# A change to a kernel

A Trainium2 kernel in Tile. Each change is traced through the code before it is run; then its result is given, and at the end why.

## The inputs

From the reference program:

~~~python
D_MODEL = 1024
BATCH = 1
SEQ = 256
DEPTH = 2
CHUNK = 64
HEAD_DIM = 64
N_SELF_HEADS = 12
N_DIFF_HEADS = 6
N_MEM_HEADS = 4
N_MEM = 256
SELF_WIDTH = N_SELF_HEADS * HEAD_DIM
MEM_WIDTH = N_MEM_HEADS * HEAD_DIM
IN_WIDTH = 3 * SELF_WIDTH + MEM_WIDTH
LEFT_CHUNKS = 8
BAND = (LEFT_CHUNKS + 1) * CHUNK
REL_CLIP = 128
N_REL = 2 * REL_CLIP + 1
Q_BLOCK = 128
D_FF = 2816
ROPE_THETA = 10000.0
EPS = 1e-6
NEG_INF = -1e30
N_MIXERS = 2
N_A_LAYERS = (DEPTH + 1) // 2
N_B_LAYERS = DEPTH // 2
DEPTH_2 = 1
N_MIXERS_2 = 3
N_LAYERS_A = len(range(0, DEPTH_2, N_MIXERS_2))
N_LAYERS_B = len(range(1, DEPTH_2, N_MIXERS_2))
N_LAYERS_C = len(range(2, DEPTH_2, N_MIXERS_2))
DEEPNORM_ALPHA = (2.0 * DEPTH_2) ** 0.25
DEEPNORM_BETA = (8.0 * DEPTH_2) ** -0.25
LN_EPS = 1e-5
A_HEADS = 8
A_HEAD_DIM = D_MODEL // A_HEADS
MOBA_BLOCK = 256
MOBA_TOPK = 3
MOBA_Q_CHUNK = 16
REL_BUCKETS = 32
REL_MAX_DIST = 128
B_GROUPS = 8
B_WIDTH = 2 * D_MODEL
B_CHUNK = 128
C_HEADS = 4
C_CHUNK = 64
def setup_inputs(seed=0):
    out = dict(first_inputs(seed))
    for name, value in second_inputs(seed + 1).items():
        if name != "x":
            out[name + "_2"] = value
    return out
def setup_inputs(seed=0):
    import zlib
    import numpy as np
    out = dict(_drawn_inputs(seed))
    spreads = {}
    factors = {'mem_norm': 6.696,
     'mem_q_norm': 8.0,
     'mem_k_norm': 8.0,
     'a_q_norm': 4.641,
     'a_k_norm': 6.18,
     'b_q_norm': 2.953,
     'b_k_norm': 2.827,
     'b_lambda_k1': 2.8,
     'b_lambda_k2': 2.752,
     'b_subln': 3.146,
     'moe_b_router_2': 2.833,
     'moe_b_gate_up_2': 8.0,
     'moe_b_down_2': 8.0}
    for name, (base, spread) in spreads.items():
        noise = np.random.default_rng([zlib.crc32(name.encode()), seed]).standard_normal(out[name].shape)
        drawn = base * np.exp(spread * noise) if base else spread * noise
        out[name] = __import__('jax').numpy.asarray(drawn.astype(out[name].dtype))
    for name, factor in factors.items():
        out[name] = (out[name] * factor).astype(out[name].dtype)
    return out
~~~

## The kernel

This version passes the check below. Parts that the changes do not touch are left out, as marked.

~~~python
import math
from contextlib import ExitStack
import numpy as np
import concourse.bass as bass
import concourse.tile as tile
from concourse import mybir
from concourse.masks import make_identity
F32 = mybir.dt.float32
F32R = mybir.dt.float32r
BF16 = mybir.dt.bfloat16
I32 = mybir.dt.int32
U32 = mybir.dt.uint32
AF = mybir.ActivationFunctionType
ALU = mybir.AluOpType
AX = mybir.AxisListType
PSUM = bass.MemoryType.PSUM
P = 128
D = 1024
KD = D // P
T = 256
NT = T // P
FF = 2816
FG = 256
NFG = FF // FG
RING = 4
RINGS = {"early": 4, "more": 1, "xt": 2, "merge": 2, "ring": RING, "parts": 6, "moe": 2}
NE = 32
LEAD = 2
EG = 2
GATHERED = 4
SLOTS = 64
AWAY = 1000.0
ROOT = (256.0 / 3) ** 2
ALPHA = 2.0 ** 0.25
BEGIN = ("t00 x00 x01 x02 x03 t01 x04 x05 x06 x07 w00 w01 w02 w03 r0 w10 t10 x10 x11 x12 x13 "
         "w11 t11 x14 x15 x16 x17 w12 w13 r1")
ORDER = (
# ... lines 38 to 42 left out
class Net:
    def __init__(self, tc, a):
        self.tc, self.nc, self.a = tc, tc.nc, a
        self.uid = 0
    def setup(self, ctx):
        nc, a = self.nc, self.a
        pool = lambda name, bufs, **kw: ctx.enter_context(self.tc.tile_pool(name=name, bufs=bufs, **kw))
# ... lines 50 to 55 left out
        self.smalls = pool("smalls", 8)
# ... lines 57 to 59 left out
        self.ps_tr = pool("ps_tr", 2, space=PSUM)
# ... lines 61 to 70 left out
    def pool(self, name, bufs, **kw):
        return self.tc.tile_pool(name=self.nm(name), bufs=bufs, reuse_waits="tile", **kw)
    def one(self, shape, name, dt=F32):
        return self.t(self.const, shape, dt, name)
    def mix_consts(self):
        nc, a = self.nc, self.a
        self.hgains = self.one([P, 6], "hgains")
        nc.sync.dma_start(self.hgains, a["h_gain"])
        for i in (0, 1, 4):
            g = self.hgain(i)
            nc.vector.tensor_scalar_mul(g, g, 0.125)
        self.sgain = self.one([P, 1], "sgain")
        nc.sync.dma_start(self.sgain, a["sub_gain"])
        nc.vector.tensor_scalar_mul(self.sgain, self.sgain, 1.0 - (0.8 - 0.6 * math.exp(-0.3)))
    def nm(self, base):
        self.uid += 1
        return f"{base}_{self.uid}"
    def t(self, pool, shape, dt, tag, bufs=None):
        kw = {} if bufs is None else {"bufs": bufs}
        return pool.tile(shape, dt, tag=tag, name=self.nm(tag), **kw)
    def scr(self, cols=512):
        return self.t(self.scratch, [P, 512], F32, "s")[:, :cols]
    def small(self, cols=1, dt=F32):
        return self.t(self.smalls, [P, cols], dt, f"c{cols}", bufs=8)
    def dgain(self, i):
        return self.dgains[:, i * KD:(i + 1) * KD]
    def hgain(self, i):
        return self.hgains[:, i:i + 1]
    def pair(self, pool):
        both = self.t(pool, [P, 2, KD, P], F32R, "w")
        return both[:, 0], both[:, 1]
    def load(self, src, pieces=1):
        raw = self.t(self.ring, [P, 2048], F32, "w")
        n = 2048 // pieces
        for i in range(pieces):
            self.nc.sync.dma_start(raw[:, i * n:(i + 1) * n], src[:, i * n:(i + 1) * n])
        return raw
    def split_steps(self, raw, pool=None):
        pool = pool or self.parts
        hi = self.t(pool, [P, 2048], F32R, "hi")
        lo = self.t(pool, [P, 2048], F32R, "lo")
        shared = self.shared
        def piece(i):
            s = slice(i * 512, (i + 1) * 512)
            self.nc.scalar.activation(hi[:, s], raw[:, s], AF.Copy)
            engine = self.nc.gpsimd if shared and i == 2 else self.nc.vector
            engine.tensor_tensor(lo[:, s], raw[:, s], hi[:, s].bitcast(F32), op=ALU.subtract)
        return (hi, lo), [lambda i=i: piece(i) for i in range(4)]
    def split(self, raw, pool=None):
        parts, steps = self.split_steps(raw, pool)
        for step in steps:
            step()
        return parts
    def unit(self, src, pool=None):
        return self.split(self.load(src), pool)
    def mm3(self, out, lh, ll, rh, rl, start, stop):
        mm = self.nc.tensor.matmul
        mm(out, lh, rh, start=start, stop=False)
        mm(out, lh, rl, start=False, stop=False)
        mm(out, ll, rh, start=False, stop=stop)
    def half_product(self, ps, xT, w, half, js=range(4)):
        hi, lo = xT
        wh, wl = w
        for j in js:
            s = slice(j * 512, (j + 1) * 512)
            self.mm3(ps, hi[:, j], lo[:, j], wh[:, s], wl[:, s], half == j == 0, half == 1 and j == 3)
    def project(self, xT, units):
        ps = self.t(self.ps_mm, [P, 512], F32, "mm")
        for half in range(2):
            self.half_product(ps, [z[:, 4 * half:4 * half + 4] for z in xT], units[half], half)
        return ps
    def rsqrt_steps(self, v, cols=1, tag=None):
        nc = self.nc
        y = self.small(cols) if tag is None else self.t(self.smalls, [P, cols], F32, tag)
        t = self.small(cols)
        def square():
            if cols == 1:
                return [lambda: nc.vector.scalar_tensor_tensor(t, y, v, y, op0=ALU.mult, op1=ALU.mult)]
            return [lambda: nc.vector.tensor_mul(t, y, v), lambda: nc.vector.tensor_mul(t, t, y)]
        step = lambda out, a, c, b, op: lambda: nc.vector.scalar_tensor_tensor(out, a, c, b, op0=op, op1=ALU.mult)
        return y, [lambda: nc.vector.tensor_scalar(y.bitcast(I32), v.bitcast(I32), -0.5, float(0x5F3759DF - (1 << 31)),
                                                   op0=ALU.mult, op1=ALU.add),
                   *square(), step(y, t, 3.0, y, ALU.subtract),
                   *square(), step(t, t, 40.0 / 3, t, ALU.subtract), step(y, t, 80.0, y, ALU.add)]
    def rsqrt(self, v, cols=1, tag=None):
        y, steps = self.rsqrt_steps(v, cols, tag)
        for step in steps:
            step()
        return y
    def rstd(self, x, eps):
        nc = self.nc
        ss = self.small()
        v = self.small()
        junk = self.t(self.scratch, [P, D], BF16, "s")
        nc.scalar.activation(junk, x, AF.Square, accum_out=ss)
        nc.vector.tensor_scalar(v, ss, ROOT / D, ROOT * eps, op0=ALU.mult, op1=ALU.add)
        return self.rsqrt(v, 1, "rs")
    def parts_of(self, ps, hi, lo, gain):
        nc = self.nc
        if gain is None:
            nc.scalar.activation(hi, ps, AF.Copy)
            nc.vector.tensor_sub(lo, ps, hi.bitcast(F32))
            return
        for j in range(ps.shape[1]):
            nc.scalar.activation(hi[:, j], ps[:, j], AF.Copy, scale=gain[:, j:j + 1])
        for j in range(ps.shape[1]):
            nc.vector.scalar_tensor_tensor(lo[:, j], ps[:, j], gain[:, j:j + 1], hi[:, j].bitcast(F32),
                                           op0=ALU.mult, op1=ALU.subtract)
    def transposed(self, src, hi, lo, gain=None):
        for h in range(2):
            self.transposed_half(src, hi, lo, gain, h)
    def transposed_half(self, src, hi, lo, gain, h):
        ps = self.t(self.ps_tr, [P, 4, P], F32, "tr")
        for j in range(4):
            k = 4 * h + j
            self.nc.tensor.transpose(ps[:, j], src[:, k * P:(k + 1) * P], self.ident)
        sl = slice(4 * h, 4 * h + 4)
        self.parts_of(ps, hi[:, sl], lo[:, sl], None if gain is None else gain[:, sl])
# ... lines 189 to 192 left out
        def turn(t, h):
            ps[t, h] = self.t(self.ps_tr, [P, 4, P], F32, "tr")
            for j in range(4):
                k = 4 * h + j
                nc.tensor.transpose(ps[t, h][:, j], self.x[t][:, k * P:(k + 1) * P], self.ident)
        def chunk(t, k):
            hi, lo = (z[:, k] for z in xT[t])
            src, g = ps[t, k // 4][:, k % 4], gain[:, k:k + 1]
            nc.scalar.activation(hi, src, AF.Copy, scale=g)
            nc.vector.scalar_tensor_tensor(lo, src, g, hi.bitcast(F32), op0=ALU.mult, op1=ALU.subtract)
        def rstd(t):
            rs[t] = self.rstd(self.x[t], 1e-6)
# ... lines 205 to 213 left out
    def enter(self, t, gain):
        hi, lo = self.pair(self.xt)
        self.transposed(self.x[t], hi, lo, gain)
        return (hi, lo), None if gain is None else self.rstd(self.x[t], 1e-6)
    def ffn(self, ins, gu, dn, then, hooks={}):
        with self.pool("ffp", 4) as self.ffp, self.pool("dparts", 2) as self.dparts:
            return self.ffn_body(ins, gu, dn, then, hooks)
    def ffn_body(self, ins, gu, dn, then, hooks):
        nc = self.nc
        acc = [[self.t(self.ps_acc, [P, 512], F32, f"acc{t}{h}") for h in range(2)] for t in range(NT)]
        guw, dnw, act, actT = {}, {}, {}, {}
        def gate_up(g, t):
            xT, rs = ins[t]
            ps = self.project(xT, guw[g])
            si, av = self.scr(FG), self.scr(FG)
            nc.scalar.activation(si, ps[:, :FG], AF.Silu, scale=rs)
            nc.vector.scalar_tensor_tensor(av, ps[:, FG:], rs, si, op0=ALU.mult, op1=ALU.mult)
            act[g, t] = av
        def turn(g, t, pool=None):
            ps = self.t(self.ps_tr, [P, 4, P], F32, "tr")
            for j in range(2):
                nc.tensor.transpose(ps[:, j], act[g, t][:, j * P:(j + 1) * P], self.ident)
            if pool is None:
                hi, lo = (self.t(self.ffp, [P, 2, P], F32R, "a" + p) for p in "hl")
            else:
                both = self.t(pool, [P, 2, 2, P], F32R, "s")
                hi, lo = both[:, 0], both[:, 1]
            self.parts_of(ps[:, :2], hi, lo, None)
            actT[g, t] = hi, lo
        def down(g, t):
            hi, lo = actT[g, t]
            wh, wl = dnw[g]
            for h in range(2):
                for j in range(2):
                    s = slice(j * D + h * 512, j * D + (h + 1) * 512)
                    self.mm3(acc[t][h], hi[:, j], lo[:, j], wh[:, s], wl[:, s],
                             g == 0 and j == 0, g == NFG - 1 and j == 1)
        def leave(t):
            for h in range(2):
                xs = self.x[t][:, h * 512:(h + 1) * 512]
                nc.vector.scalar_tensor_tensor(xs, acc[t][h], 0.5, xs, op0=ALU.mult, op1=ALU.add)
# ... lines 255 to 283 left out
        def second():
            down(last, 1)
            leave(1)
            return then(1)
        return [first, second]
    def head_norm(self, raw, heads, dh, eps=1e-6, pool=False):
        nc = self.nc
        sq = self.scr(heads * dh).rearrange("p (h d) -> p h d", h=heads)
        nc.gpsimd.tensor_tensor(sq, raw, raw, op=ALU.mult)
        v = self.small(heads)
        nc.vector.tensor_reduce(v, sq, axis=AX.X, op=ALU.add)
        nc.vector.tensor_scalar(v, v, ROOT / dh, ROOT * eps, op0=ALU.mult, op1=ALU.add)
        r = self.rsqrt(v, heads)
        engine = nc.gpsimd if pool else nc.vector
        engine.tensor_tensor(raw, raw, r.unsqueeze(2).to_broadcast([P, heads, dh]), op=ALU.mult)
    def turn_heads(self, raw, n, outs):
        nc = self.nc
        ps = self.t(self.ps_tr, [P, 4, P], F32, "tr")
        for j in range(n):
            nc.tensor.transpose(ps[:, j], raw[:, j * P:(j + 1) * P], self.ident)
        for first, count, dest, scale in outs:
            nc.scalar.activation(dest, ps[:, first:first + count], AF.Copy, scale=scale)
    def scores(self, qT, kT, nk, dh):
        nc = self.nc
        sc = [self.t(self.ps_acc, [P, 2, 256], F32, f"acc0{s}") for s in range(2)]
        for p in range(2):
            for s in range(2):
                if dh == 64:
                    q, k = (z[s * 64:(s + 1) * 64, p] for z in (qT, kT))
                else:
                    q, k = qT[:, 2 * p + s], kT[:, 2 * p + s]
                nc.tensor.matmul(sc[s][:, p, :nk], q, k, start=True, stop=True)
        return sc
# ... lines 317 to 343 left out
    def turn_blocks(self, blocks, dest, vector):
        nc = self.nc
        ps = self.t(self.ps_tr, [P, 4, P], F32, "tr")
        for i, b in enumerate(blocks):
            nc.tensor.transpose(ps[:, i], b, self.ident)
        src = ps[:, :len(blocks)]
        if len(dest.shape) == 4:
            src = src.rearrange("p (a b) q -> p a b q", a=dest.shape[1])
        if vector:
            nc.vector.tensor_copy(dest, src)
        else:
            nc.scalar.activation(dest, src, AF.Copy)
    def turn_causal(self, e, t, heads, pT):
        for b in range(t + 1):
            self.turn_blocks([e[:, h, b * P:(b + 1) * P] for h in range(heads)], pT[:, :, t + b], b == 0)
    def weigh(self, pT, v, dh, o_hi, o_lo):
        nc = self.nc
        per = P // dh
# ... lines 362 to 372 left out
    def mem_enter(self, l):
        self.mem = []
        for t in range(NT):
            m = self.t(self.ffp, [P, D], F32, "mem", bufs=1)
            self.nc.sync.dma_start(m, self.a["mem"][t * P:(t + 1) * P])
            hi, lo = (self.t(self.ffp, [P, KD, P], F32R, f"mem{p}", bufs=2) for p in "hl")
            self.transposed(m, hi, lo, self.dgain(4 + l))
            self.mem.append(((hi, lo), self.rstd(m, 1e-6)))
# ... lines 381 to 407 left out
    def rope_tables(self):
        nc, a = self.nc, self.a
        S = self.scr
# ... lines 411 to 462 left out
    def merge_into(self, oT, w_out):
        self.oT, self.mps, self.mw, self.mu = oT, {}, w_out, {}
# ... lines 465 to 476 left out
    def mixer(self, l, ins, then):
        with self.pool("mix", 1) as self.mix, self.pool("att", 2) as self.att:
            return self.mixer_body(l, ins, then)
    def mixer_body(self, l, ins, then):
# ... lines 481 to 487 left out
        qT, kT, bias, pT, sums, w, raws, probs, outs = ({} for _ in range(9))
        w_in = a["w_in"][l]
        chunks = {0: 0, "m": 2, 1: 4, 2: 6}
        def dest(c):
            return [z[:, chunks[c]:chunks[c] + 2] for z in oT]
        def pj_mem_v(t):
            if t == 0:
                w["m"] = [self.unit(w_in[3, h]) for h in range(2)]
            xT, rs = ins[t]
            ps = self.project(xT, w["m"])
            raw = raws["m", t] = self.scr(256)
            nc.scalar.activation(raw, ps[:, :256], AF.Copy, scale=rs)
            nc.scalar.activation(v[:, t, :256], ps[:, 256:], AF.Copy, scale=rs)
            self.head_norm(raw.rearrange("p (h d) -> p h d", h=4), 4, 64)
        def pj_v(t):
            if t == 0:
                w["v"] = [self.unit(w_in[4, h]) for h in range(2)]
            xT, rs = ins[t]
            ps = self.project(xT, w["v"])
            nc.scalar.activation(v[:, t, 256:], ps, AF.Copy, scale=rs)
# ... lines 508 to 520 left out
        def turn(c, t):
            sl = slice(t * P, (t + 1) * P)
            if c == "m":
                self.turn_heads(raws[c, t], 2, [(0, 2, qmT[:, :, sl], self.hgain(l))])
                return
            if t == 0:
                qT[c] = self.t(self.mix, [P, 2, T], F32, "qT", bufs=2)
                kT[c] = self.t(self.mix, [P, 2, T], F32, "kT", bufs=2)
            gq, gk = (1.0, 1.0) if diff else (self.hgain(4), self.hgain(5))
            self.turn_heads(raws[c, t], 4, [(0, 2, qT[c][:, :, sl], gq), (2, 2, kT[c][:, :, sl], gk)])
# ... lines 531 to 589 left out
        def turn_out(c):
            ps = self.t(self.ps_tr, [P, 4, P], F32, "tr")
            for i in range(4):
                nc.tensor.transpose(ps[:, 2 * (i % 2) + i // 2], outs[c][:, i * P:(i + 1) * P], self.ident)
            ps = ps.rearrange("p (h t) q -> p h (t q)", t=NT)
            hi, lo = dest(c)
            nc.scalar.activation(hi, ps, AF.Copy, scale=self.sgain)
            nc.vector.scalar_tensor_tensor(lo, ps, self.sgain, hi.bitcast(F32), op0=ALU.mult, op1=ALU.subtract)
        def out_mem():
            ps = self.t(self.ps_acc, [P, 2, 256], F32, f"acc1{self.pv}")
            self.pv = 1 - self.pv
            for p in range(2):
                for s in range(2):
                    for b in range(2):
                        h = 2 * p + s
                        nc.tensor.matmul(ps[64 * s:64 * s + 64, p], self.vm[:, b, h * 64:(h + 1) * 64],
                                         pT["m"][p][:, s, b], start=b == 0, stop=b == 1)
            self.parts_of(ps, *dest("m"), None)
        def product(h, t):
            self.merge(h, t, range(4))
        def chunk(h, t, c):
            self.merge(h, t, (2 * c + 2, 2 * c + 3))
            if c == 2:
                xs = self.x[t][:, h * 512:(h + 1) * 512]
                nc.vector.tensor_add(xs, xs, self.mps[t, h])
        def enter(t):
            left.append(then(0) if t == 0 else lambda: then(1))
        def alone():
            self.shared = False
        left = []
# ... lines 620 to 688 left out
        def turn(c, t):
            g = c // 2
            sl = slice(t * P, (t + 1) * P)
            hs = slice(c % 2 * 2, c % 2 * 2 + 2)
            self.turn_heads(raws[c, t], 4, [(0, 2, qT[g][:, hs, sl], P ** -0.5), (2, 2, kT[g][:, hs, sl], 1.0)])
        def pj_v(c, t):
            if t == 0:
                w["v", c] = [self.unit(a["w_in2"][4 + c, h]) for h in range(2)]
            ps = self.project(ins[t][0], w["v", c])
            nc.scalar.activation(v[:, t, c * 512:(c + 1) * 512], ps, AF.Copy)
        def attend(c, t):
            nk = (t + 1) * P
            sc = self.scores(qT[c][:, :, t * P:(t + 1) * P], kT[c][:, :, :nk], nk, 128)
            probs[c, t], _ = self.softmax(sc, nk, lambda h: bias[c][h // 2][:, h % 2, 256 - nk:])
        def flip(c, t):
            if t == 0:
                pT[c] = self.t(self.att, [P, 4, 3, P], F32, "pT")
            self.turn_causal(probs[c, t], t, 4, pT[c])
        def out(c):
            both = self.t(self.keep, [P, 2, 4, T], F32R, "qk" if c else "oT")
            oT.append([both[:, 0], both[:, 1]])
            self.weigh(pT[c], lambda h, b: v[:, b, c * 512 + h * 128:c * 512 + (h + 1) * 128], 128, *oT[c])
# ... lines 711 to 739 left out
        def late():
            flip(1, 1)
            out(1)
        return late
    def moe_consts(self):
# ... lines 745 to 749 left out
        both = self.scr(2 * KD * NE).rearrange("p (i k n) -> p i k n", i=2, k=KD)
        b_r, rows = self.scr(NE), self.scr(2 * NE).rearrange("p (i n) -> p i n", i=2)
# ... lines 752 to 775 left out
        self.before = self.one([P, P], "before", BF16)
        nc.gpsimd.affine_select(self.before, self.ones, pattern=[[1, P]], compare_op=ALU.is_gt, fill=0.0,
                                base=0, channel_multiplier=-1)
    def land(self):
        nc = self.nc
        x = self.x
        half = [slice(h * 512, (h + 1) * 512) for h in range(2)]
        st = [self.t(self.smalls, [P, 2, 6], F32, "st", bufs=2) for t in range(NT)]
        mv = [self.t(self.smalls, [P, 2], F32, "mv", bufs=2) for t in range(NT)]
        less = [self.t(self.smalls, [P, 1], F32, "less", bufs=2) for t in range(NT)]
        r, steps, lg = {}, {}, {}
        def add(t, h):
            xs = x[t][:, half[h]]
            nc.vector.scalar_tensor_tensor(xs, xs, ALPHA, self.mps[t, h], op0=ALU.mult, op1=ALU.add)
            nc.vector.bn_stats(st[t][:, h], xs)
        def stats(t):
            nc.vector.bn_aggr(mv[t], st[t])
            v = self.small()
            nc.vector.tensor_scalar(v, mv[t][:, 1:2], ROOT, ROOT * 1e-5, op0=ALU.mult, op1=ALU.add)
            nc.vector.tensor_scalar_mul(less[t], mv[t][:, :1], -1.0)
            r[t], steps[t] = self.rsqrt_steps(v, 1, "rs")
        def step(t, n):
            for _ in range(n):
                steps[t].pop(0)()
        def norm(t, h):
            xs = x[t][:, half[h]]
            nc.vector.tensor_scalar(xs, xs, less[t], r[t], op0=ALU.add, op1=ALU.mult)
        def turned(t):
            xT = []
            for h in range(2):
                ps = self.t(self.ps_tr, [P, 4, P], F32, "tr")
                for j in range(4):
                    k = 4 * h + j
                    nc.tensor.transpose(ps[:, j], x[t][:, k * P:(k + 1) * P], self.ident)
                xh = self.scr().rearrange("p (k q) -> p k q", k=4)
                nc.scalar.activation(xh, ps, AF.Copy)
                xT.append(xh)
            return xT
        def product(t, xT):
            lg[t] = ps = self.t(self.ps_acc, [P, 4, P], F32, f"acc1{t}")
            for k in range(KD):
                nc.tensor.matmul(ps[:, 0, :NE], xT[k // 4][:, k % 4], self.w_r[:, k], start=k == 0, stop=k == KD - 1)
        with self.tc.manual_schedule(engines={mybir.EngineType.DVE, mybir.EngineType.Activation}):
# ... lines 819 to 834 left out
            step(1, len(steps[1]))
            route = [self.route(t, lg[t], less[t], r[t]) for t in range(NT)]
            def go(t, n):
                for _ in range(n):
                    next(route[t], None)
# ... lines 840 to 847 left out
            go(0, 1)
            hot = [self.one_hot(0, slice(0, EG))]
            banks = self.gather_banks()
            for k in range(GATHERED):
                if k == 2:
                    go(1, 5)
                self.gather_tile(0, k, hot[0], banks[k // 2][:, k % 2], k % 2 == 0, False)
            hot.append(self.one_hot(1, slice(0, EG)))
        return hot, banks
    def route(self, t, ps, less, r):
        nc = self.nc
        lg = self.one([P, NE], f"logit{t}")
        nc.vector.scalar_tensor_tensor(lg, self.gain_r, less, ps[:, 0, :NE], op0=ALU.mult, op1=ALU.add)
        yield
        nc.vector.scalar_tensor_tensor(lg, lg, r, self.bias_r, op0=ALU.mult, op1=ALU.add)
        yield
        top = self.one([P, 8], f"top{t}")
        ix = self.small(8, U32)
        ixf = self.small(8)
        nc.vector.max(top, lg)
        yield
        nc.vector.max_index(ix, top, lg)
        yield
        nc.vector.tensor_copy(ixf, ix)
        sel = self.small(NE)
        yield
        nc.vector.tensor_scalar(sel, self.ids, ixf[:, 0:1], None, op0=ALU.is_equal)
        for j in range(1, 3):
            yield
            nc.vector.scalar_tensor_tensor(sel, self.ids, ixf[:, j:j + 1], sel, op0=ALU.is_equal, op1=ALU.add)
        ch = self.one([P, NE], f"ch{t}", BF16)
        yield
        nc.vector.scalar_tensor_tensor(ch, self.ids, ixf[:, 3:4], sel, op0=ALU.is_equal, op1=ALU.add)
        self.chosen.append(ch)
        yield
        for u in range(t):
            nc.tensor.matmul(ps[:, 1, :NE], self.ones, self.chosen[u], start=u == 0, stop=False)
        nc.tensor.matmul(ps[:, 1, :NE], self.before, ch, start=t == 0, stop=True)
        pos = self.one([P, NE], f"pos{t}")
# ... lines 887 to 902 left out
    def plan_rest(self):
        nc = self.nc
        ps = self.t(self.ps_tr, [P, 4, P], F32, "tr")
        for t in range(NT):
            nc.tensor.matmul(ps[:, 0, :NE], self.ones, self.chosen[t], start=t == 0, stop=t == NT - 1)
        cnt = self.small(NE)
        nb = self.small(NE)
        nc.vector.tensor_copy(cnt, ps[:, 0, :NE])
        nc.vector.tensor_scalar(nb, cnt, float(SLOTS), None, op0=ALU.is_gt)
        for r in range(2, T // SLOTS):
            nc.vector.scalar_tensor_tensor(nb, cnt, float(r * SLOTS), nb, op0=ALU.is_gt, op1=ALU.add)
        end = self.t(self.moep, [P, NE], F32, "rest_end")
        first = self.t(self.moep, [P, NE], F32, "rest_first")
        nc.vector.tensor_copy(end, nb)
        step = 1
        while step < NE:
            old = self.small(NE)
            nc.vector.tensor_copy(old, end)
            nc.vector.tensor_add(end[:, step:], old[:, step:], old[:, :NE - step])
            step *= 2
        nc.vector.tensor_sub(first, end, nb)
        total = self.t(self.moep, [P, 1], I32, "rest_total")
        nc.vector.tensor_copy(total, end[:, NE - 1:])
        return [total, first, end]
    def rest(self, n, first, end, pick, spare, acc, ln):
        nc, a = self.nc, self.a
        turn = self.t(self.moep, [P, 1], F32, "turn")
        nc.vector.memset(turn, 0.0)
        with self.tc.For_i(0, n, 1):
            here, late = self.small(NE), self.small(NE)
            junk = self.small(NE)
            nc.vector.tensor_scalar(here, end, turn, None, op0=ALU.is_gt)
            nc.vector.tensor_scalar(late, first, turn, None, op0=ALU.is_gt)
            nc.vector.tensor_sub(here, here, late)
            def at(v, start=0.0):
                r = self.small()
                nc.vector.tensor_tensor_reduce(junk, v, here, 1.0, start, ALU.mult, ALU.add, r)
                return r
            ef = at(self.ids)
            ei = self.small(1, I32)
            nc.vector.tensor_copy(ei, ef)
            base = at(first)
            nc.vector.tensor_sub(base, turn, base)
            nc.vector.tensor_scalar(base, base, 1.0, float(SLOTS), op0=ALU.add, op1=ALU.mult)
            nc.vector.tensor_scalar_add(turn, turn, 1.0)
            pos, gate = [], []
            for t in range(NT):
                p = at(self.pos[t])
                nc.vector.tensor_sub(p, p, base)
                pos.append(p)
                gate.append(at(self.gates[t]))
            pk = self.t(self.smalls, [P, 2], F32, "pkr")
            for h in range(2):
                nc.vector.tensor_copy(pk[:, h:h + 1], at(pick[:, :, h]))
            hot = [self.one_hot_of(t, pos[t]) for t in range(NT)]
            xg = self.scr().rearrange("p (k s) -> p k s", k=KD)
            self.gather(hot, xg)
            gT = self.back(self.gated(hot, gate, 1), 1)
            e = nc.sync.value_load(ei[:1, :1], min_val=0, max_val=NE - 1)
            gu, dn = a["w_gu"][bass.ds(e, 1)], a["w_dn"][bass.ds(e, 1)]
            def load(i, src):
                nc.sync.dma_start(spare[i % 2], src)
                return spare[i % 2]
            banks = self.gate_up_banks(pk)
            for k in range(KD):
                self.gate_up(banks[0], xg[:, k], load(k, gu[0, k * P:(k + 1) * P]), k)
            y = self.down(self.turn_act(self.gated_unit(*banks)),
                          lambda i: load(i, dn[0, i * 256:(i + 1) * 256].rearrange("(c p) d -> p c d", c=2)))
            for h in range(2):
                hs = slice(64 * h, 64 * h + 64)
                for t in range(NT):
                    so_far = self.scr()
                    nc.vector.tensor_copy(so_far, acc[t][h])
                    nc.tensor.matmul(acc[t][h], self.ident, so_far, start=True, stop=False)
                    nc.tensor.matmul(acc[t][h], gT[t][hs, 0], y[hs], start=False, stop=True)
            self.finish(acc, ln)
    def bias_rows(self):
        nc = self.nc
        self.brow = rows = self.one([P, 2, 512], "brow", F32R)
        for gu in range(2):
            raw = self.scr()
            nc.gpsimd.dma_start(raw, self.a["b_gu"][:, gu])
            hi = self.t(self.scratch, [P, 512], F32R, "s")
            nc.vector.tensor_copy(hi, raw)
            for h in range(2):
                a, b = slice(64 * h, 64 * h + 32), slice(64 * h + 32, 64 * h + 64)
                nc.vector.tensor_copy(rows[a, gu], raw[a])
                nc.vector.tensor_sub(rows[b, gu], raw[b], hi[b].bitcast(F32))
        self.pick = pick = self.one([P, NE, 2], "pick")
        nc.gpsimd.memset(pick, 0.0)
        for i in range(4):
            s = slice(32 * i, 32 * i + 32)
            nc.gpsimd.tensor_copy(pick[s, :, i // 2], self.ident[s, s])
    def gather_banks(self):
        return [self.t(pool, [P, 2, 256], F32, tag)[:, :, :EG * SLOTS] for pool, tag in
                ((self.ps_acc, "acc00"), (self.ps_acc, "acc01"), (self.ps_tr, "tr"), (self.ps_tr, "tr"))]
    def gather_tile(self, t, k, hot, out, start, stop):
        self.nc.tensor.matmul(out, self.x[t][:, k * P:(k + 1) * P], hot, start=start, stop=stop)
    def gathered(self, k2, ps, xg):
        n = xg.shape[-1]
        for j in range(2):
            k = 2 * k2 + j
            g, b = (self.ln1[:, i:i + 1] for i in (k, KD + k))
            if j:
                self.nc.scalar.activation(xg[:, k], ps[:, j, :n], AF.Identity, scale=g, bias=b)
            else:
                self.nc.vector.tensor_scalar(xg[:, k], ps[:, j, :n], g, b, op0=ALU.mult, op1=ALU.add)
    def gather(self, hot, xg):
        n = xg.shape[-1]
        for k2 in range(KD // 2):
            ps = self.t(self.ps_tr, [P, 2, 256], F32, "tr")
            for j in range(2):
                for t in range(NT):
                    self.gather_tile(t, 2 * k2 + j, hot[t], ps[:, j, :n], t == 0, t == NT - 1)
            self.gathered(k2, ps, xg)
    def one_hot(self, t, es):
        return self.one_hot_of(t, self.pos[t][:, es])
    def one_hot_of(self, t, pos):
        n = pos.shape[-1]
        shape = [P, n, SLOTS]
        oh = self.scr(n * SLOTS)
        self.nc.vector.tensor_tensor(oh.rearrange("p (e s) -> p e s", e=n),
                                     self.slots.unsqueeze(1).to_broadcast(shape),
                                     pos.unsqueeze(2).to_broadcast(shape), op=ALU.is_equal)
        return oh
    def gated(self, hot, gate, n):
        out = []
        for t in range(NT):
            g = self.scr(n * 2 * SLOTS).rearrange("p (e c s) -> p e c s", e=n, c=2)
            for c in range(2):
                self.nc.vector.tensor_mul(g[:, :, c], hot[t].rearrange("p (e s) -> p e s", e=n),
                                          gate[t].unsqueeze(2).to_broadcast([P, n, SLOTS]))
            out.append(g)
        return out
    def back(self, gated, n):
        nc = self.nc
        out = []
        for t in range(NT):
            ps = self.t(self.ps_tr, [P, 4, P], F32, "tr")
            for e in range(n):
                nc.tensor.transpose(ps[:, e], gated[t][:, e].rearrange("p c s -> p (c s)"), self.ident)
            gT = self.t(self.moep, [P, n, P], F32, f"back{t}") if n > 1 else self.scr(P).unsqueeze(1)
            nc.scalar.activation(gT, ps[:, :n], AF.Copy, scale=1.0 / 1.702)
            out.append(gT)
        return out
    def expert_units(self):
        a = self.a
        gu = lambda e, ks: (a["w_gu"][e, k * P:(k + 1) * P] for k in ks)
        yield from gu(0, range(LEAD))
        for e in range(NE):
            yield from gu(e, range(LEAD, KD))
            if e + 1 < NE:
                yield from gu(e + 1, range(LEAD))
            for i in range(4):
                yield a["w_dn"][e, i * 256:(i + 1) * 256].rearrange("(c p) d -> p c d", c=2)
    def fetch(self, src=None):
        i = self.loads % sum(RINGS.values())
        self.loads += 1
        for name, n in RINGS.items():
            if i < n:
                break
            i -= n
        tag = "w" if name != "parts" else ("hi", "lo")[i % 2]
        raw = self.t(self.rings[name], [P, 2048], F32, tag)
        if self.loads == NE * 12:
            for c in range(2):
                self.nc.sync.dma_start(raw[:, c * D:(c + 1) * D], src[:, c])
        elif src is not None:
            self.nc.sync.dma_start(raw, src)
        return raw
    def prefetch(self, name, n=None):
        if name not in self.rings:
            self.rings[name] = self.ctx.enter_context(self.pool(name, RINGS[name], side="right"))
        self.ahead += [self.fetch(next(self.units)) for _ in range(n or RINGS[name])]
    def unit_of_expert(self):
        return self.ahead.pop(0) if self.ahead else self.fetch(next(self.units))
    def gate_up_banks(self, pick):
        nc = self.nc
        ps = [self.t(self.ps_mm, [P, 512], F32, "mm") for _ in range(2)]
        pk = self.t(self.scratch, [P, 512], F32R, "s")[:, :2 * SLOTS].rearrange("p (h s) -> p h s", h=2)
        nc.gpsimd.tensor_copy(pk, pick.unsqueeze(2).to_broadcast([P, 2, SLOTS]))
        return ps, pk.rearrange("p h s -> p (h s)")
    def gate_up(self, ps, xk, w, k):
        for gu in range(2):
            for h in range(2):
                c = gu * D + h * 512
                self.nc.tensor.matmul(ps[gu][64 * h:64 * h + 64], xk, w[:, c:c + 512], start=k == 0, stop=False)
    def gated_unit(self, ps, pk):
        nc = self.nc
        for gu in range(2):
            nc.tensor.matmul(ps[gu], pk, self.brow[:, gu], start=False, stop=True)
        g, u = self.scr(), self.scr()
        nc.vector.tensor_scalar_min(g, ps[0], 7.0)
        nc.scalar.activation(g, g, AF.Silu, scale=1.702)
        nc.vector.tensor_scalar(u, ps[1], 7.0, -7.0, op0=ALU.min, op1=ALU.max)
        nc.vector.scalar_tensor_tensor(u, u, 1.0, g, op0=ALU.add, op1=ALU.mult)
        return u
    def turn_act(self, u):
        nc = self.nc
        pt = self.t(self.ps_tr, [P, 4, P], F32, "tr")
        for j in range(4):
            nc.tensor.transpose(pt[:, j], u[:, j * P:(j + 1) * P], self.ident)
        aT = self.scr().rearrange("p (j s) -> p j s", j=4)
        nc.scalar.activation(aT, pt, AF.Copy)
        return aT
    def down(self, aT, unit):
        nc = self.nc
        py = self.t(self.ps_tr, [P, 512], F32, "tr")
        for i in range(4):
            w = unit(i)
            for c in range(2):
                h, j = i // 2, i % 2 * 2 + c
                for d in range(2):
                    nc.tensor.matmul(py[64 * d:64 * d + 64], aT[:, j, 64 * h:64 * h + 64],
                                     w[:, c * D + d * 512:c * D + d * 512 + 512],
                                     start=i == 0 and c == 0, stop=i == 3 and c == 1)
        y = self.scr()
        nc.vector.tensor_copy(y, py)
        return y
    def moe(self):
        with self.pool("moe", RINGS["moe"]) as self.rings["moe"], self.pool("moep", 1) as self.moep:
            self.moe_body()
    def down_bias(self, acc):
        nc = self.nc
        bd = [self.t(self.scratch, [NE, 512], F32, "s") for h in range(2)]
        for h in range(2):
            nc.gpsimd.dma_start(bd[h], self.a["b_dn"][:, h * 512:(h + 1) * 512])
        for t in range(NT):
            ps = self.t(self.ps_tr, [P, 4, P], F32, "tr")
            nc.tensor.transpose(ps[:NE, 0], self.gates[t], self.ident)
            gT = self.scr(P)[:NE]
            nc.vector.tensor_copy(gT, ps[:NE, 0])
            for h in range(2):
                nc.tensor.matmul(acc[t][h], gT, bd[h], start=False, stop=False)
    def moe_body(self):
        nc, a = self.nc, self.a
        hot, banks = self.land()
        acc = [[None, None], [None, None]]
        group, bank, back = {}, {}, {}
        def start(e):
            bank[e] = self.gate_up_banks(self.pick[:, e])
            if e % EG == 0:
                es = slice(e, e + EG)
                xg = self.t(self.moep, [P, KD, EG * SLOTS], F32, "xg")
                group[e // EG] = xg, [self.one_hot(t, es) for t in range(NT)] if e else hot
                if e:
                    self.gather(group[e // EG][1], xg)
        def product(e, k):
            xg, hot = group[e // EG]
            if e == 0 and k % 2 == 0:
                for j in range(2):
                    for t in range(0 if k >= GATHERED else 1, NT):
                        self.gather_tile(t, k + j, hot[t], banks[k // 2][:, j], t == j == 0, t == j == 1)
                self.gathered(k // 2, banks[k // 2], xg)
            j = e % EG
            self.gate_up(bank[e][0], xg[:, k, j * SLOTS:(j + 1) * SLOTS], self.unit_of_expert(), k)
        def weights(e):
            if e == 0:
                for t in range(NT):
                    self.gate(t)
            es = slice(e, e + EG)
            back[e // EG] = self.back(self.gated(group[e // EG][1], [g[:, es] for g in self.gates], EG), EG)
        def residual(t):
            tiles = []
            for h in range(2):
                ps = self.t(self.ps_tr, [P, 4, P], F32, "tr")
                xT = self.scr().rearrange("p (k q) -> p k q", k=4)
                for j in range(4):
                    k = 4 * h + j
                    nc.tensor.transpose(ps[:, j], self.x[t][:, k * P:(k + 1) * P], self.ident)
                    g, b = (self.ln1_alpha[:, i:i + 1] for i in (k, KD + k))
                    nc.vector.tensor_scalar(xT[:, j], ps[:, j], g, b, op0=ALU.mult, op1=ALU.add)
                tiles.append(xT)
            return tiles
        def add_residual(t, tiles):
            for h in range(2):
                for j in range(4):
                    nc.tensor.matmul(acc[t][h][:, j * P:(j + 1) * P], tiles[h][:, j], self.ident, start=False, stop=False)
        def combine(e, y):
            gT = back[e // EG]
            for t in range(NT):
                for h in range(2):
                    hs = slice(64 * h, 64 * h + 64)
                    if e == 0:
                        acc[t][h] = self.t(self.ps_acc, [P, 512], F32, f"acc{t}{h}")
                    nc.tensor.matmul(acc[t][h], gT[t][hs, e % EG], y[hs], start=e == 0, stop=e == NE - 1)
        start(0)
        for k in range(LEAD):
            product(0, k)
        for e in range(NE):
            for k in range(LEAD, KD):
                product(e, k)
                if e and k == LEAD:
                    combine(e - 1, y)
                    if e == 1:
                        self.down_bias(acc)
                    if e == NE // 2:
                        add_residual(0, residual(0))
                    if e == NE - 1:
                        last = residual(1)
            if e == 2:
                plan = self.plan_rest()
            if e == 5:
                plan[0] = nc.values_load(plan[0][:1, :1], min_val=0, max_val=T * 4 // SLOTS)
            if e == NE - 1:
                break
            u = self.gated_unit(*bank[e])
            if e % EG == 0:
                weights(e)
            start(e + 1)
            product(e + 1, 0)
            aT = self.turn_act(u)
            for k in range(1, LEAD):
                product(e + 1, k)
            y = self.down(aT, lambda i: self.unit_of_expert())
        with self.tc.manual_schedule(engines={mybir.EngineType.PE}):
            u = self.gated_unit(*bank[e])
            add_residual(1, last)
            y = self.down(self.turn_act(u), lambda i: self.unit_of_expert())
        spare = [self.fetch() for _ in range(2)]
        ln = self.fetch(a["ln2"])
        combine(NE - 1, y)
        self.finish(acc, ln)
        self.rest(*plan, self.pick, spare, acc, ln)
    def finish(self, acc, ln):
        nc = self.nc
        less, r, steps, z = {}, {}, {}, {}
        half = [slice(h * 512, (h + 1) * 512) for h in range(2)]
        g, b = ln[:, :D], ln[:, D:]
        def stats(t):
            st = self.t(self.smalls, [P, 2, 6], F32, "st", bufs=2)
            for h in range(2):
                nc.vector.bn_stats(st[:, h], acc[t][h])
            mv = self.t(self.smalls, [P, 2], F32, "mv", bufs=2)
            nc.vector.bn_aggr(mv, st)
            v = self.small()
            less[t] = self.t(self.smalls, [P, 1], F32, "less", bufs=2)
            nc.vector.tensor_scalar(v, mv[:, 1:2], ROOT, ROOT * 1e-5, op0=ALU.mult, op1=ALU.add)
            nc.vector.tensor_scalar_mul(less[t], mv[:, :1], -1.0)
            r[t], steps[t] = self.rsqrt_steps(v)
        def centre(t, h):
            z[t, h] = self.scr()
            if t and h:
                nc.vector.scalar_tensor_tensor(z[t, h], acc[t][h], less[t], g[:, half[h]], op0=ALU.add, op1=ALU.mult)
            else:
                nc.scalar.activation(z[t, h], acc[t][h], AF.Identity, bias=less[t])
                nc.gpsimd.tensor_tensor(z[t, h], z[t, h], g[:, half[h]], op=ALU.mult)
        def scale(t, h):
            nc.vector.scalar_tensor_tensor(z[t, h], z[t, h], r[t], b[:, half[h]], op0=ALU.mult, op1=ALU.add)
            nc.sync.dma_start(self.out[t * P:(t + 1) * P, half[h]], z[t, h])
        with self.tc.manual_schedule(engines={mybir.EngineType.DVE}):
            stats(0)
            centre(0, 0)
            centre(0, 1)
            stats(1)
            centre(1, 0)
            for pair in zip(steps[0], steps[1]):
                for step in pair:
                    step()
            scale(0, 0)
            centre(1, 1)
            scale(0, 1)
            scale(1, 0)
            scale(1, 1)
def halves(w):
    K, N = w.shape
    return w.reshape(K // 512, 4, P, N // 512, 512).transpose(3, 0, 2, 1, 4).reshape(N // 512, K // 512, P, 2048)
def gate_up_units(g, u):
    both = np.stack([g.reshape(D, NFG, FG), u.reshape(D, NFG, FG)], 2)
    return halves(both.reshape(D, NFG * 512))
def down_units(w):
    return w.reshape(NFG, 2, P, D).transpose(0, 2, 1, 3).reshape(NFG, P, 2048)
def rows(v):
    return np.broadcast_to(np.asarray(v).reshape(1, -1), (P, np.asarray(v).size))
def buckets(rel):
    n = np.maximum(rel, 0)
    large = 16 + (np.log(np.maximum(n, 1) / 16) / math.log(8) * 16).astype(np.int32)
    return np.where(n < 16, n, np.minimum(large, 31))
def layout(z):
    z = {k: np.asarray(v) for k, v in z.items()}
    o = {"x": z["x"][0], "mem": z["mem"][0], "pos": z["positions"].reshape(NT, P).T}
    o["freq"] = rows(1.0 / np.float32(10000.0) ** (np.arange(0, 64, 2, dtype=np.float32) / np.float32(64)))
    cols = lambda v: v.reshape(KD, P).T
    o["d_gain"] = np.concatenate([cols(z[n][l]) for n in ("ffn1_norm", "mix_norm", "mem_norm", "ffn2_norm")
                                  for l in range(2)], 1)
    hg = [z["mem_q_norm"][0], z["mem_q_norm"][1], z["mem_k_norm"][0], z["mem_k_norm"][1],
          z["a_q_norm"][0], z["a_k_norm"][0]]
    o["h_gain"] = np.stack([np.concatenate([v, v]) for v in hg], 1)
    o["sub_gain"] = z["b_subln"].reshape(P, 1)
    o["b_gain"] = rows(np.concatenate([z["b_q_norm"][0], z["b_k_norm"][0]]))
    o["lam"] = rows(np.concatenate([z["b_lambda_" + n][0] for n in ("q1", "k1", "q2", "k2")]))
    for i in "12":
        o["gu" + i] = np.stack([gate_up_units(z[f"ffn{i}_w_gate"][l], z[f"ffn{i}_w_up"][l]) for l in range(2)])
# ... lines 1296 to 1299 left out
    w = z["w_in"]
    q, k, v, qm = (w[:, :, s] for s in (slice(0, 768), slice(768, 1536), slice(1536, 2304), slice(2304, 2560)))
    w = np.concatenate([np.concatenate([q[:, :, c * 256:(c + 1) * 256], k[:, :, c * 256:(c + 1) * 256]], 2)
                        for c in range(3)] + [qm, v], 2)
# ... lines 1304 to 1311 left out
    o["m_bias"] = z["rel_bias_2"].T[:, buckets(rel)].transpose(1, 0, 2).reshape(P, 2, 4, 256)
    o["ln2"] = rows(np.concatenate([z["ln_g_2"][0, 1], z["ln_b_2"][0, 1]]))
    o["ln1_cols"] = np.concatenate([cols(z["ln_g_2"][0, 0]), cols(z["ln_b_2"][0, 0])], 1)
    o["w_r"] = z["moe_w_router_2"][0].reshape(KD, P, NE).transpose(1, 0, 2)
    o["b_r"] = rows(z["moe_b_router_2"][0])
    bg = z["moe_b_gate_up_2"][0].reshape(NE, 2, 2, 512).transpose(2, 0, 1, 3)
    o["b_gu"] = np.stack([bg, bg], 1).reshape(P, 2, 512)
    o["b_dn"] = z["moe_b_down_2"][0]
    o["w_gu"] = z["moe_w_gate_up_2"][0]
    o["w_dn"] = z["moe_w_down_2"][0]
    return {k: np.ascontiguousarray(v) for k, v in o.items()}
def build(tc, a, out):
    net = Net(tc, a)
    with ExitStack() as ctx:
        net.ctx, net.out = ctx, out
        net.setup(ctx)
        net.dense()
        net.moe()
def kernel(**inputs):
    import concourse.bacc as bacc
    from concourse.bass_utils import run_bass_kernel_spmd
    arrays = layout(inputs)
    nc = bacc.Bacc("TRN2", target_bir_lowering=False, num_devices=1)
    aps = {n: nc.dram_tensor(n, v.shape, mybir.dt.from_np(v.dtype), kind="ExternalInput").ap()
           for n, v in arrays.items()}
    out = nc.dram_tensor("out", (T, D), F32, kind="ExternalOutput").ap()
    with tile.TileContext(nc) as tc:
        build(tc, aps, out)
    r = run_bass_kernel_spmd(nc, [arrays], core_ids=[0])
    return r.results[0]["out"].reshape(1, T, D)
~~~

## The check

Each version is built for the chip and then run in the instruction-level simulator with its race detector on. The run must end, and the outputs must be finite and agree with the reference within bounds. A version can fail by a data race, a semaphore race, a deadlock, NaN or inf, wrong values, a read of memory that it has not written, or a refusal by the build. The simulator fills memory that was never written with NaN and refuses most reads of bytes that still belong to an earlier tile. Tile gives a tile its slot at its first write; tiles of one tag take their slots in the order in which the code first writes them, while other ready work may be reordered; a deadlock over slots is found when the kernel is built. The race detector takes semaphore waits and drains, with what follows from them, as order. Queue order serves between TensorE's matmuls and transposes, except in the row-tile case below; on another engine it does not order a compute instruction's write after an earlier compute instruction's read, whatever the distance. It also counts as data races, when nothing orders them, two engines on one PSUM bank and 32-partition quadrant, reads included; two matmuls from different row tiles of one tiling mode into one bank and quadrant; and two Pool instructions in which different Q7 cores both read or both write the same 16 partitions, the cores being counted from each operand's start partition. A wait on an engine's compute instruction covers its earlier compute instructions. Most reads of SBUF or PSUM bytes last written under another tensor's name are refused, padding included.

## Change 1, to the kernel above

~~~diff
--- before.py
+++ after.py
@@ -975,7 +975,7 @@
                     nc.vector.tensor_copy(so_far, acc[t][h])
                     nc.tensor.matmul(acc[t][h], self.ident, so_far, start=True, stop=False)
                     nc.tensor.matmul(acc[t][h], gT[t][hs, 0], y[hs], start=False, stop=True)
-            self.finish(acc, ln)
+            self.finish(acc, [ln])
     def bias_rows(self):
         nc = self.nc
         self.brow = rows = self.one([P, 2, 512], "brow", F32R)
@@ -1054,7 +1054,11 @@
             if e + 1 < NE:
                 yield from gu(e + 1, range(LEAD))
             for i in range(4):
-                yield a["w_dn"][e, i * 256:(i + 1) * 256].rearrange("(c p) d -> p c d", c=2)
+                if e + 1 < NE:
+                    yield a["w_dn"][e, i * 256:(i + 1) * 256].rearrange("(c p) d -> p c d", c=2)
+                else:
+                    rows, cols = (slice(j * 512, (j + 1) * 512) for j in (i % 2, i // 2))
+                    yield a["w_dn"][e, rows, cols].rearrange("(c p) d -> p c d", c=4)
     def fetch(self, src=None):
         i = self.loads % sum(RINGS.values())
         self.loads += 1
@@ -1066,7 +1070,7 @@
         raw = self.t(self.rings[name], [P, 2048], F32, tag)
         if self.loads == NE * 12:
             for c in range(2):
-                self.nc.sync.dma_start(raw[:, c * D:(c + 1) * D], src[:, c])
+                self.nc.sync.dma_start(raw[:, c * D:(c + 1) * D], src[:, 2 * c:2 * c + 2])
         elif src is not None:
             self.nc.sync.dma_start(raw, src)
         return raw
@@ -1117,6 +1121,19 @@
                                      w[:, c * D + d * 512:c * D + d * 512 + 512],
                                      start=i == 0 and c == 0, stop=i == 3 and c == 1)
         y = self.scr()
+        nc.vector.tensor_copy(y, py)
+        return y
+    def down_half(self, aT, h, unit):
+        nc = self.nc
+        py = self.t(self.ps_tr, [P, 512], F32, "tr")[:, :256]
+        for r in range(2):
+            w = unit()
+            for j in range(4):
+                for q in range(2):
+                    nc.tensor.matmul(py[64 * q:64 * q + 64], aT[:, j, 64 * r:64 * r + 64],
+                                     w[:, j * 512 + q * 256:j * 512 + (q + 1) * 256],
+                                     start=r == j == 0, stop=r == 1 and j == 3)
+        y = self.scr(256)
         nc.vector.tensor_copy(y, py)
         return y
     def moe(self):
@@ -1185,7 +1202,7 @@
                     hs = slice(64 * h, 64 * h + 64)
                     if e == 0:
                         acc[t][h] = self.t(self.ps_acc, [P, 512], F32, f"acc{t}{h}")
-                    nc.tensor.matmul(acc[t][h], gT[t][hs, e % EG], y[hs], start=e == 0, stop=e == NE - 1)
+                    nc.tensor.matmul(acc[t][h], gT[t][hs, e % EG], y[hs], start=e == 0, stop=False)
         start(0)
         for k in range(LEAD):
             product(0, k)
@@ -1218,23 +1235,31 @@
         with self.tc.manual_schedule(engines={mybir.EngineType.PE}):
             u = self.gated_unit(*bank[e])
             add_residual(1, last)
-            y = self.down(self.turn_act(u), lambda i: self.unit_of_expert())
-        spare = [self.fetch() for _ in range(2)]
-        ln = self.fetch(a["ln2"])
-        combine(NE - 1, y)
-        self.finish(acc, ln)
+            aT = self.turn_act(u)
+            def half(h):
+                y, gT = self.down_half(aT, h, self.unit_of_expert), back[e // EG]
+                for q in range(2):
+                    for t in range(NT):
+                        s = slice(64 * q, 64 * q + 64)
+                        nc.tensor.matmul(acc[t][h][:, q * 256:(q + 1) * 256], gT[t][s, e % EG], y[s],
+                                         start=False, stop=q == 1)
+            half(0)
+            rows = []
+            def others():
+                half(1)
+                rows.extend(self.fetch(src) for src in (None, None, a["ln2"]))
+            self.finish(acc, rows, others)
+        *spare, ln = rows
         self.rest(*plan, self.pick, spare, acc, ln)
-    def finish(self, acc, ln):
+    def finish(self, acc, rows, others=lambda: None):
         nc = self.nc
         less, r, steps, z = {}, {}, {}, {}
         half = [slice(h * 512, (h + 1) * 512) for h in range(2)]
-        g, b = ln[:, :D], ln[:, D:]
+        st = [self.t(self.smalls, [P, 2, 6], F32, "st", bufs=2) for t in range(NT)]
         def stats(t):
-            st = self.t(self.smalls, [P, 2, 6], F32, "st", bufs=2)
-            for h in range(2):
-                nc.vector.bn_stats(st[:, h], acc[t][h])
+            nc.vector.bn_stats(st[t][:, 1], acc[t][1])
             mv = self.t(self.smalls, [P, 2], F32, "mv", bufs=2)
-            nc.vector.bn_aggr(mv, st)
+            nc.vector.bn_aggr(mv, st[t])
             v = self.small()
             less[t] = self.t(self.smalls, [P, 1], F32, "less", bufs=2)
             nc.vector.tensor_scalar(v, mv[:, 1:2], ROOT, ROOT * 1e-5, op0=ALU.mult, op1=ALU.add)
@@ -1243,14 +1268,19 @@
         def centre(t, h):
             z[t, h] = self.scr()
             if t and h:
-                nc.vector.scalar_tensor_tensor(z[t, h], acc[t][h], less[t], g[:, half[h]], op0=ALU.add, op1=ALU.mult)
+                nc.vector.scalar_tensor_tensor(z[t, h], acc[t][h], less[t], rows[-1][:, half[h]],
+                                               op0=ALU.add, op1=ALU.mult)
             else:
                 nc.scalar.activation(z[t, h], acc[t][h], AF.Identity, bias=less[t])
-                nc.gpsimd.tensor_tensor(z[t, h], z[t, h], g[:, half[h]], op=ALU.mult)
+                nc.gpsimd.tensor_tensor(z[t, h], z[t, h], rows[-1][:, half[h]], op=ALU.mult)
         def scale(t, h):
-            nc.vector.scalar_tensor_tensor(z[t, h], z[t, h], r[t], b[:, half[h]], op0=ALU.mult, op1=ALU.add)
+            b = rows[-1][:, D + h * 512:D + (h + 1) * 512]
+            nc.vector.scalar_tensor_tensor(z[t, h], z[t, h], r[t], b, op0=ALU.mult, op1=ALU.add)
             nc.sync.dma_start(self.out[t * P:(t + 1) * P, half[h]], z[t, h])
         with self.tc.manual_schedule(engines={mybir.EngineType.DVE}):
+            for t in range(NT):
+                nc.vector.bn_stats(st[t][:, 0], acc[t][0])
+            others()
             stats(0)
             centre(0, 0)
             centre(0, 1)
~~~

### Trace

1. The hunks, in order.
- `rest`: passes `[ln]` to `finish`.
- `expert_units`: the four down units of expert 31 become 512×512 blocks of `w_dn`, shape [128, 4, 512].
- `fetch`: load 384 takes `src[:, 2 * c:2 * c + 2]` into `raw[:, c * D:(c + 1) * D]`.
- `down_half`: new; `py` is 256 columns of a "tr" PSUM tile, `y` is `self.scr(256)`.
- `combine`: `stop=False`; now called for e = 0..30 only.
- Tail of `moe_body`: `half(h)` adds expert 31 into `acc[t][h]` in two 256-column pieces; `spare` and `ln` are fetched in `others`, under manual schedules.
- `finish`: both "st" tiles made up front, h = 0 statistics first, then `others()`; gain and bias through `rows[-1]`.

2. Do the new units carry the right weights? `rows` takes j = i % 2 and `cols` takes j = i // 2. Unit 0 is rows 0–511, columns 0–511; unit 1 rows 512–1023, columns 0–511; units 2 and 3 repeat this for columns 512–1023. With `c=4`, `w[p, j*512 + d]` is row 512r + 128j + p. The old `down` paired `aT[:, j, 64*h:64*h+64]` with unit i, chunk c, row 256i + 128c + p, and 256i + 128c = 512h + 128j. `down_half` pairs `aT[:, j, 64*r:64*r+64]` with row 512r + 128j + p, the same contraction. `half(0)` consumes units 0 and 1, `half(1)` units 2 and 3.

3. Shapes of the loads. Per expert 8 + 4 = 12 units, 384 in all, so `self.loads == NE * 12` is still unit 3 of expert 31. Its two DMAs write 1024 elements per partition from [128, 2, 512], covering columns 0–2047. Units 0–2 move [128, 4, 512] into [128, 2048], 2048 elements each side, in contiguous runs of 2 KiB.

4. `down_half` accumulation. `py[64q:64q+64]` is [64, 256] fp32, inside one bank; the moving operand is `w[:, j*512 + q*256 : +256]`. For r = j = 0, q = 0 starts partitions 0–63 and q = 1 starts 64–127. The Trainium skill, page "PSUM — Partial Sum Buffer", states that a first matmul clears the written bits of the bank only on the quadrants it writes, so the q = 1 start leaves the q = 0 sum alone. Eight matmuls per q follow through r = 1, j = 3. All contract over 128 partitions, so they differ in column tile only. The copy reads 128 × 256 elements, all written. `y[64q + s, n]` is slot s, output column 512h + 256q + n.

5. Values of the adds in `half`. `gT[t][s, e % EG]` with e = 31 takes group 15, index 1. `gated` writes the same gate for c = 0 and 1, so partitions 0–63 and 64–127 of `gT` hold the same slots. The product lands in `acc[t][h][:, 256q:256q+256]`, which matches step 4. Bits of the whole bank were set by `combine(0)` with `start=True` over all 512 columns and 128 partitions, and nothing restarts it, so `start=False` adds. Arithmetically the sum equals the old one.

6. Which array rows and which bank do those adds use? Operands `gT[t][s]` and `y[s]` start at partition 64q and span 64, so q = 0 is the row tile at 0 and q = 1 the row tile at 64, both 64 rows by 128 columns. For h = 0 the TensorE order is:
- q=0, t=0: row tile 0 into `acc00`, columns 0–255
- q=0, t=1: row tile 0 into `acc10`, columns 0–255
- q=1, t=0: row tile 64 into `acc00`, columns 256–511
- q=1, t=1: row tile 64 into `acc10`, columns 256–511

`acc00` is [128, 512] fp32, one 2 KiB bank, and each output spans all four quadrants. The first and third matmuls write one bank from different row tiles of one tiling mode, and so do the second and fourth. The same PSUM page states that different row tiles cannot use one bank at the same time, that software must synchronise them, and that disjoint columns of a bank still collide. In the old `combine`, `hs` followed h, so `acc[t][0]` saw only row tile 0 and `acc[t][1]` only row tile 64; `scores` likewise gives each s its own tile. That pairing is what the new loop breaks.

7. Does a wait separate the first matmul from the third? Both read `y`, written by the single `nc.vector.tensor_copy(y, py)`, and `gT[0]`, written earlier in `back`. The wait on the copy is met before the first matmul, so the third needs nothing new from VectorE. No other engine reads the q = 0 result before the third: `bn_stats(st[t][:, 0], acc[t][0])` comes after all four. The column ranges are disjoint, and Tile gives two TensorE instructions on one bank queue order only. The matmul between them is another row-tile-0 write to a different bank, neither a wait nor a drain. `manual_schedule(engines={PE})` fixes issue order, which the check does not accept across row tiles. The pair is unordered, on every schedule, first in `half(0)` and again in `half(1)` on `acc01` and `acc11`. There the q = 0 writes from row tile 0 also go to banks that `combine(30)` wrote from row tile 64, but they wait on the copy of `y`, which waits on later matmuls, and that covers the earlier ones.

8. "st" slots. `bufs=2`, two tiles, first written t = 0 then t = 1 by the h = 0 statistics, released after `bn_aggr`. The two "st" tiles of `land` were released long before. `st[t][:, 1]` is written in `stats(t)` after `half(1)`, so `bn_aggr` reads both halves written.

9. Ring slots. `sum(RINGS.values())` is 21. The fetch order is unchanged: loads 381–384, two empty fetches, then `ln2` as load 387. Loads 383 and 384 take slots released by matmuls about 21 units earlier, which do not depend on `finish`. `rows[-1]` is first read in `centre`, after `others()` has filled it; in `rest` it is `[ln]`, and `ln[:, half[h]]` and `ln[:, D + 512h : ...]` equal the old `g` and `b` slices.

10. "tr" and scratch. The two `py` tiles take the two "tr" slots in turn after `pt`, each freed by its copy. On VectorE the order is copy of `y` (h=0), two statistics, copy of `y` (h=1); on TensorE `half(0)` precedes `half(1)`, so no cycle forms. The scratch depth is set in lines of `setup` that are left out; `aT` now lives through `half(1)`, with only two further "s" tiles written in that time. The Trainium skill does not say how nested manual schedules, or `stop=True` on half a bank, are treated by the builder; its PSUM page gives the last-matmul flag no observable effect.

11. Weighing. Weights, shapes, flags and slots close in steps 2–5 and 8–10. The certain fault is the pair of steps 6–7: row tiles 0 and 64 writing the bank of `acc[t][0]` with queue order alone between them. It is met in `half(0)`, before any output is stored. A refusal at build over the nested schedule is possible but no printed line shows it. The forecast is a data race in the form of a PSUM bank conflict.

Verdict before the run: it fails with a data race (chance of passing: 10 in 100).

### Result

The version failed with a data race.

~~~text
PsumBankConflict: PSUM bank conflict (core 0): PE WRITE(acc00_1810_10449) and the earlier PE WRITE(acc00_1810_10449) both use PSUM bank 0, partitions 0-31, and nothing orders them: the earlier instruction is PE instruction #7266 and engine PE is only synchronized with PE instructions through #7265. PSUM collision: two Tensor Engine matmuls from different row tiles (stationary operands at SBUF partitions 0 and 64, tiling mode 64x128) write the same PSUM bank quadrant (partitions 0-127 and 0-127) without ordering. The PE array runs different row tiles of one tiling mode concurrently; on trn2 this is NRT error 1004 (PSUM_COLLISION) at 4 or more fp32 columns per matmul and silently wrong sums at 1-2 columns.
Prior Instruction I-14318 :  PE Matmult wait:S[DVE_49]>=2034 out=[dt.float32@acc00_1810_10449_set:[[512, 128], [1, 256]]] in=[dt.float32@s_2676_14316_set:[[512, 64], [1, 256]], dt.float32@back0_2643_14153_set+128:[[256, 64], [1, 128]]] start_tensor_calc=False stop_tensor_calc=False tile_size=(64, 128) tile_position=(0, 0) 
Current Instruction I-14320 :  PE Matmult out=[dt.float32@acc00_1810_10449_set+256:[[512, 128], [1, 256]]] in=[dt.float32@s_2676_14316_set+32768:[[512, 64], [1, 256]], dt.float32@back0_2643_14153_set+16512:[[256, 64], [1, 128]]] start_tensor_calc=False stop_tensor_calc=True tile_size=(64, 128) tile_position=(64, 0)  update:S[PE_49]+=3
~~~

## Trying a fix

Steps 6–7 found this: I-14318, tile_position (0, 0), and I-14320, (64, 0), are the q=0 and q=1 adds of `half(0)` at t=0, both into `acc00`, unordered. One row tile per bank must carry both column pieces; zero blocks in `y` permit a 128-row contraction.

~~~diff
--- before.py
+++ after.py
@@ -1134,6 +1134,9 @@
                                      w[:, j * 512 + q * 256:j * 512 + (q + 1) * 256],
                                      start=r == j == 0, stop=r == 1 and j == 3)
-        y = self.scr(256)
-        nc.vector.tensor_copy(y, py)
+        y = self.scr()
+        nc.gpsimd.memset(y, 0.0)
+        for q in range(2):
+            s = slice(64 * q, 64 * q + 64)
+            nc.vector.tensor_copy(y[s, q * 256:(q + 1) * 256], py[s])
         return y
     def moe(self):
@@ -1239,9 +1242,6 @@
             def half(h):
                 y, gT = self.down_half(aT, h, self.unit_of_expert), back[e // EG]
-                for q in range(2):
-                    for t in range(NT):
-                        s = slice(64 * q, 64 * q + 64)
-                        nc.tensor.matmul(acc[t][h][:, q * 256:(q + 1) * 256], gT[t][s, e % EG], y[s],
-                                         start=False, stop=q == 1)
+                for t in range(NT):
+                    nc.tensor.matmul(acc[t][h], gT[t][:, e % EG], y, start=False, stop=True)
             half(0)
             rows = []
~~~

Each bank now gets one add from all 128 rows, so no two row tiles meet there. `gT` repeats the gates in both partition halves, and the zero blocks keep each column piece to its own half. The "s" tile keeps its slot size; its first write moves to Pool, which is a small slot risk. The larger risk is a fault in the reordered `finish` that the first stop hid. Slots already passed the build, so passing is likely. Chance of passing: 85 in 100.

The patched version passed the check.

The patched version passed the check; it was not run on a chip. The patch cures the fault in `half(0)` and, through the same lines, in `half(1)`, and keeps the split into halves and the early statistics. Each add now multiplies zero blocks along with the data, and `y` needs a Pool `memset` and two copies in place of one copy. The try's "must" was too strict: a wait between the q = 0 and q = 1 writes would also have ordered the two row tiles. No other printed place needs mending.

## Why change 1 failed

The rule that decides the case is in the Trainium skill, page "PSUM — Partial Sum Buffer": different row tiles of one tiling mode may not write one bank and quadrant at the same time, even at disjoint columns, and software must synchronise them. Before the change `combine` tied `hs` to h, so `acc[t][h]` received 64-row adds from one row tile only.

A chip could be harmed if the two writes overlap in time: the page gives error 1004 at four or more fp32 columns per matmul, and these write 256. That was not run on a chip, and one matmul stands between them.

The trace in hindsight. Steps 6 and 7 decided it: they named the row tiles, the bank and the missing wait. Step 5 holds too, and the patched version rests on it: both partition halves of `gT` hold the same slots, so one 128-row add against zero blocks gives the same sum.

The doubts of steps 10 and 11 about the build are settled: the failing version built, with its nested manual schedules and `stop=True` on half a bank. The patched version keeps the nested schedules, stops each group with one add over the whole bank, and ran to its end. It adds no scratch tile, so the scratch depth, which step 10 left to omitted lines, sufficed. The repeat on `acc01` and `acc11` went unreported, and the patched version removes it with the same lines.

To carry over. When a change re-slices matmul operands by partition or splits a PSUM output by columns, list the operand start partition and the bank of each matmul. Two row tiles of one tiling mode writing one bank and quadrant need a wait or a drain that orders them, directly or through other instructions, even at disjoint columns.
